# A change to a kernel

A Trainium2 kernel in raw Bass for eight cores. Each change is traced through the code before it is run; then its result is given, and at the end why.

## The inputs

From the reference program:

~~~python
D_MODEL = 1024
BATCH = 8
SEQ = 2048
DEPTH = 1
GRID_W = 64
MIX_WIDTH = D_MODEL
FOURIER_WIDTH = MIX_WIDTH // 2
N_FOURIER_GROUPS = 4
FG_DIM = FOURIER_WIDTH // N_FOURIER_GROUPS
NA_WIDTH = MIX_WIDTH - FOURIER_WIDTH
HEAD_DIM = 64
NA_HEADS = NA_WIDTH // HEAD_DIM
WIN_R_MAX = 8
WIN_C = 16
IN_COLS = FOURIER_WIDTH + 3 * NA_WIDTH
D_FF = 2816
CONV_W = 3
N_MOD = 6
EPS = 1e-6
NEG_INF = -1e30
kernel_name = "hybrid_fourier_natten_convffn_adaln"
def setup_inputs(seed: int = 0) -> dict:
    key = jax.random.key(seed)
    ks = jax.random.split(key, 20)
    L, D = DEPTH, D_MODEL
    nrm = jax.random.normal
    return {
        "x": nrm(ks[0], (BATCH, SEQ, D), jnp.float32),
        "c": nrm(ks[1], (BATCH, D), jnp.float32),
        "w_ada": nrm(ks[2], (L, D, N_MOD * D), jnp.float32) * (0.5 * D ** -0.5),
        "b_ada": nrm(ks[3], (L, N_MOD * D), jnp.float32) * 0.02,
        "g_mix": 1.0 + 0.02 * nrm(ks[4], (L, D), jnp.float32),
        "w_in": nrm(ks[5], (L, D, IN_COLS), jnp.float32) * D ** -0.5,
        "w_four": nrm(ks[6], (L, N_FOURIER_GROUPS, FG_DIM, FG_DIM), jnp.float32) * FG_DIM ** -0.5,
        "rpb": nrm(ks[7], (L, NA_HEADS, 2 * WIN_R_MAX - 1, 2 * WIN_C - 1), jnp.float32) * 0.1,
        "g_four_out": 1.0 + 0.02 * nrm(ks[8], (L, FOURIER_WIDTH), jnp.float32),
        "g_na_out": 1.0 + 0.02 * nrm(ks[9], (L, NA_WIDTH), jnp.float32),
        "w_out": nrm(ks[10], (L, MIX_WIDTH, D), jnp.float32) * MIX_WIDTH ** -0.5,
        "g_ffn": 1.0 + 0.02 * nrm(ks[11], (L, D), jnp.float32),
        "w_up": nrm(ks[12], (L, D, 2 * D_FF), jnp.float32) * D ** -0.5,
        "conv_w": nrm(ks[13], (L, CONV_W, 2 * D_FF), jnp.float32) * CONV_W ** -0.5,
        "conv_b": nrm(ks[14], (L, 2 * D_FF), jnp.float32) * 0.02,
        "w_down": nrm(ks[15], (L, D_FF, D), jnp.float32) * D_FF ** -0.5,
        "g_final": 1.0 + 0.02 * nrm(ks[16], (D,), jnp.float32),
    }
~~~

## The kernel

This version passes the check below. Parts that the changes do not touch are left out, as marked.

~~~python
import math
from contextlib import ExitStack
import numpy as np
import ml_dtypes
import concourse.bass as bass
import concourse.mybir as mybir
from concourse.bass_utils import run_bass_kernel_spmd
F32 = mybir.dt.float32
BF16 = mybir.dt.bfloat16
AF = mybir.ActivationFunctionType
ALU = mybir.AluOpType
D = 1024
S = 2048
NT = 16
DFF = 2816
NFC = 22
EPS = 1e-6
ENGS = ("pe", "act", "dve", "pool", "sp")
TAIL = {"pe": 150.0, "act": 180.0, "dve": 150.0, "pool": 200.0, "sp": 50.0}
DMA_RATE = 270.0
DMA_LAT = 2300.0
DMA_ISSUE = {"sp": 450.0, "pool": 650.0, "act": 450.0}
DMA_FLIGHT = 2600000
class Bank:
    __slots__ = ("n", "pool", "phys", "left", "ops", "done_at", "members", "after")
    def __init__(self, n, pool):
        self.n = n
        self.pool = pool
        self.phys = None
        self.left = 0
        self.ops = []
        self.members = []
        self.after = ()
        self.done_at = 0.0
# ... lines 35 to 37 left out
class Prog:
    G = 64
    def __init__(self, small_end):
        self.ops = []
        self.w = {}
        self.r = {}
        self.base = {}
        self.small_end = small_end
        self.cls = 0.0
        self.dma_last = {}
        self.tag = ""
# ... lines 49 to 85 left out
    def add(self, engs, fn, dur, reads=(), writes=(), banks=(), keys_r=(), keys_w=(), dma=None, nbytes=0, prio=None, tag=None):
        op = Op()
        op.idx = len(self.ops)
        op.engs = (engs,) if isinstance(engs, str) else tuple(engs)
        op.fn = fn
        op.dur = dur
        op.prio = (self.cls if prio is None else prio, op.idx)
        op.preds = {}
        op.succs = []
        op.banks = []
        op.dma = dma
        op.nbytes = nbytes
        op.signal = False
        op.start = None
        op.tag = tag or self.tag
        rset, wset = set(), set()
        for a in reads:
            rset |= self.reg(a)
        for a in writes:
            wset |= self.reg(a)
        rset |= set(("k", k) for k in keys_r)
        wset |= set(("k", k) for k in keys_w)
        def dep(d, raw):
            if d is None or d is op:
                return
            op.preds[d] = op.preds.get(d, False) or raw
        for g in rset:
            dep(self.w.get(g), True)
        for g in wset:
            dep(self.w.get(g), False)
            for d in self.r.get(g, ()):
                dep(d, False)
        for b, i in banks:
            if b not in op.banks:
                op.banks.append(b)
                b.left += 1
                b.members.append(op)
            for q in (range(b.n) if i is None else ((i,) if isinstance(i, int) else i)):
                g = ("b", id(b), q)
                dep(self.w.get(g), True)
                self.w[g] = op
        for g in rset:
            self.r.setdefault(g, set()).add(op)
        for g in wset:
            self.w[g] = op
            self.r[g] = set()
        if dma is not None:
            dep(self.dma_last.get(dma), True)
            self.dma_last[dma] = op
        self.ops.append(op)
        return op
# ... lines 137 to 150 left out
        def gate(op):
            t = op.nbytes
            for d in reversed(flight):
                t += d.nbytes
                if t > DMA_FLIGHT:
                    return d
            return None
        def push(op):
            for e in op.engs:
                cand[e].append(op)
# ... lines 161 to 269 left out
    def emit(self, nc, final_groups):
# ... lines 271 to 313 left out
        with ExitStack() as st:
            esem = {e: st.enter_context(nc.semaphore("s_" + e)) for e in ENGS}
            dsem = {g: st.enter_context(nc.semaphore("d_" + g)) for g in cnt}
# ... lines 317 to 341 left out
            def _(eng):
                run("pe", eng)
            @block.scalar
            def _(eng):
                run("act", eng)
            @block.vector
            def _(eng):
                run("dve", eng)
            @block.gpsimd
            def _(eng):
                run("pool", eng)
            @block.sync
            def _(eng):
                run("sp", eng)
def mm_ns(n, m=128):
    return max(n / 2.4 + 2.5, 56.0 if m > 64 else 30.0)
def act_ns(n, psum, ptr=0, accum=False):
    return n / 1.2 + (50 if psum else 93) + 93 * ptr + (93 if accum else 0)
def dve_ns(n, mode=1.0, ptr=0):
    return n / (0.96 * mode) + 65 + 61 * ptr
def _rs(r):
    return min(max(r - 4, 0), 24)
U_SLOTS = (1, 2, -2, 3, 4, 5, 6, 7)
# ... lines 365 to 367 left out
    kc = p % 64
# ... lines 369 to 405 left out
_CONST = None
def _layout_inputs(inp):
    global _CONST
    if _CONST is None:
        _CONST = _host_constants()
    f32 = np.float32
    def bc(v):
        return np.ascontiguousarray(np.broadcast_to(np.asarray(v, f32)[None, :], (128, v.shape[0])))
    def col(v, nch):
        return np.asarray(v, f32).reshape(nch, 128).T
# ... lines 416 to 425 left out
    w_in = np.asarray(inp["w_in"][0], f32)
    wi = np.zeros((16, 128, 1024), f32)
    cols = [1024 + 128 * j for j in range(4)] + [512 + 128 * j for j in range(4)] + [128 * j for j in range(4)]
    for j, c0 in enumerate(cols):
# ... lines 430 to 433 left out
    colp = np.concatenate(
        [col(b_ada[1024 * b:1024 * (b + 1)], 8) for b in (1, 0, 4, 3)]
        + [col(inp["g_mix"][0], 8), col(inp["g_ffn"][0], 8), col(inp["g_four_out"][0], 4), col(inp["g_na_out"][0], 4),
           np.asarray(inp["conv_w"][0], f32).reshape(3, 44, 128).transpose(2, 0, 1).reshape(128, 132),
           col(inp["conv_b"][0], 44)], axis=1)
# ... lines 439 to 459 left out
def build_nc():
    nc = bass.Bass("TRN2", target_bir_lowering=False)
    def din(name, shape, dt=F32):
        return nc.dram_tensor(name, shape, dt, kind="ExternalInput").ap()
    x = din("x", [S, D])
    ccol = din("ccol", [128, 8])
    w_ada = din("w_ada", [6, 4, 128, 8, 256])
# ... lines 467 to 469 left out
    w_in = din("w_in", [16, 128, 1024])
# ... lines 471 to 474 left out
    colp_d = din("colp", [128, 232])
# ... lines 476 to 478 left out
    y_out = nc.dram_tensor("y", [S, D], F32, kind="ExternalOutput").ap()
    x2_d = nc.dram_tensor("x2s", [S, D], F32, kind="Internal").ap()
    K = 1024
    BASE = nc.sbuf_base + (-nc.sbuf_base) % 64
    P = Prog(BASE + 3200)
    st = ExitStack()
    def T(name, off, shape, dt):
        n = int(np.prod(shape[1:])) * (2 if dt == BF16 else 4)
        assert BASE + off + n <= 229368, (name, off, n)
        t = nc.alloc_sbuf_tensor_at(name, list(shape), dt, offset=BASE + off)
        P.base[t.name] = BASE + off
        return t[:]
    with st:
        ps = st.enter_context(nc.psum_tensor("ps", [128, 8, 512], F32))
        pos = [0]
        def small(name, shape, dt):
            n = int(np.prod(shape[1:])) * (2 if dt == BF16 else 4)
            t = T(name, pos[0], shape, dt)
            pos[0] += n + (-n) % 32
            return t
        ctab = small("ctab_s", [128, 514], BF16)
        colp = small("colp_s", [128, 232], F32)
# ... lines 501 to 503 left out
        epsb = small("epsb", [128, 1], F32)
        G1 = small("G1", [128, 8], F32)
        G2 = small("G2", [128, 8], F32)
        sh1 = small("sh1", [128, 8], BF16)
        sh2 = small("sh2", [128, 8], F32)
        bcol = small("bcol", [128, 12], F32)
        ss = small("ss", [128, 5, 16], F32)
        rstd = small("rstd", [128, 5, 16], F32)
        rden = small("rden", [128, 4, 4], F32)
        ue5 = small("ue5", [128, 4], BF16)
# ... lines 514 to 521 left out
        gmix = colp[:, 32:40]
# ... lines 523 to 527 left out
        win = T("win", R0, [128, 12, 8, 128], BF16)
        winv = T("winv", R0 + 24 * K, [128, 8, 512], BF16)
        hT2 = T("hT2", R0, [128, 8, S], BF16)
        ftab = T("ftab_s", R0, [128, 4, 4, 512], BF16)
        PQ = T("PQ", R0 + 16 * K, [128, 4, 4, 512], BF16)
        R1 = R0 + 32 * K
        hT = [T(f"hT{i}", R1 + i * 8 * K, [128, 8, 512], BF16) for i in range(2)]
        ue = T("ue", R1, [128, 4, 1024], BF16)
        fy = [T(f"fy{i}", R1 + o * K, [128, 512], F32) for i, o in enumerate((12, 14, 0, 2))]
        yfb = [T(f"yfb{i}", R1 + 4 * K + i * K, [128, 512], BF16) for i in range(4)]
# ... lines 538 to 540 left out
        R2 = R1 + 16 * K
        pT = [T(f"pT{i}", R2 + i * 2 * K, [128, 2, 4, 128], BF16) for i in range(3)]
        pX = [T(f"pX{i}", R2 + 6 * K + i * 2 * K, [128, 2, 4, 2, 64], BF16) for i in range(2)]
        peX = [T(f"peX{i}", R2 + 10 * K + i * K, [128, 512], BF16) for i in range(2)]
        NWUP = 6
        wup = [T(f"wup{i}", R2 + i * 2 * K, [128, 8, 128], BF16) for i in range(NWUP)]
        raw = [T(f"raw{i}", R2 + 12 * K + i * 2 * K, [128, 1024], BF16) for i in range(2)]
        gt1 = T("gt1", R2 + 12 * K, [128, D], F32)
        sgm = T("sgm", R2 + 12 * K, [128, S], BF16)
        R3 = R2 + 16 * K
        U = T("U", R3, [128, 4, 2, 8, 128], BF16)
        UX = T("UX", R3 + 16 * K, [128, 512], BF16)
        Q0 = R3 + 17 * K
        mst = [T(f"mst{i}", o_, [128, 8, 256], F32) for i, o_ in enumerate((R3, R3 + 8 * K, Q0 + 32 * K, Q0 + 40 * K))]
        qT = T("qT", Q0, [128, NT, 4, 128], BF16)
        yna = T("yna", Q0, [128, NT, 4, 128], BF16)
        kT = T("kT", Q0 + 32 * K, [128, 4, S], BF16)
        Vx = T("Vx", Q0 + 48 * K, [128, NT, 8, 65], BF16)
# ... lines 559 to 563 left out
        R4 = R3 + 88 * K
        assert O0 + 6 * K <= R4
        uT = T("uT", R4, [128, 4, S], BF16)
        yfT = T("yfT", R4, [128, 4, S], BF16)
        wd = T("wd", R4, [128, NFC, D], BF16)
        NSTG = 4
        stg = [T(f"stg{i}", R4 + 16 * K + i * 4 * K, [128, 1024], F32) for i in range(NSTG)]
        stb = [T(f"stb{i}", R4 + 16 * K + i * 4 * K, [128, 8, 256], BF16) for i in range(NSTG)]
        xs = [T(f"xs{i}", R4 + 32 * K + i * 4 * K, [128, D], F32) for i in range(3)]
        wo = T("wo", R4 + 16 * K, [128, 8, 1024], BF16)
        NXR = 7
        xr = [T(f"xr{i}", (R1 if i < 4 else R4 + 16 * K) + i * 4 * K, [128, D], F32) for i in range(NXR)]
        gt2 = T("gt2", R4 + 44 * K, [128, D], F32)
        bv = T("bv", R4 + 44 * K, [128, 512], F32)
        xn = [T(f"xn{i}", R4 + 48 * K + i * 2 * K, [128, D], BF16) for i in range(2)]
        gfin = T("gfin_s", R4 + 48 * K, [128, D], F32)
        AB = T("AB", R4 + 48 * K, [128, 2, 4, 128], BF16)
        wf = T("wf", R4 + 50 * K, [128, 4, 128], BF16)
        p512 = T("p512", R4 + 51 * K, [128, 512], BF16)
        NXD = 4
# ... lines 584 to 586 left out
        SB_ = [0, 2]
        FB_ = [4, 5, 6, 7]
        MB_ = [0, 4]
        DB_ = [0, 1, 2, 3, 4, 5, 6, 7]
        def V(b, i, lo, hi, p0=0, p1=128):
            return ps[p0:p1, b.phys + i, lo:hi]
        def Vb(b, i=0):
            return ps[:, b.phys + i, :].bitcast(BF16)
        def dma(q, out, in_, sem, nbytes, reads=(), writes=(), keys_r=(), keys_w=(), tag="dma", prio=None):
            sem = sem + ("w" if q == "pool" else "")
            P.add(q, lambda e: e.dma_start(out=out, in_=in_), 0, reads=reads, writes=writes, keys_r=keys_r, keys_w=keys_w,
                  dma=sem, nbytes=nbytes, prio=prio, tag=tag)
        def load(q, out, in_, sem, nbytes, tag="load", **kw):
            dma(q, out, in_, sem, nbytes, writes=[out], tag=tag, **kw)
        def mms(banks, items, tag, dur=None, extra_r=()):
            rd = []
            t = 0.0
            for of, l, r, s0, s1 in items:
                rd += [l, r]
                n = int(np.prod([d[1] for d in list(r.ap)[1:]]))
                m = int(np.prod([d[1] for d in list(l.ap)[1:]]))
                t += mm_ns(n, m)
            def fn(e):
                return [e.matmul(of(), lhsT=l, rhs=r, start=s0, stop=s1) for of, l, r, s0, s1 in items]
            return P.add("pe", fn, dur or t, reads=rd, banks=banks, tag=tag)
        def trs(banks, items, tag):
            def fn(e):
                return [e.transpose(out=of(), in_=i, identity=ident) for of, i in items]
            return P.add("pe", fn, 60.0 * len(items), reads=[i for _, i in items] + [ident], banks=banks, tag=tag)
        def nfree(ap):
            return int(np.prod([d[1] for d in list(ap.ap)[1:]]))
        def ACT(out, in_, func, n, scale=None, bias=None, accum=None, banks=(), reads=None, writes=None, tag="act", psum_out=False):
            kw = {}
            ptr = 0
            rd = [] if callable(in_) else [in_]
            wr = [out]
            for nm, v in (("scale", scale), ("bias", bias)):
                if v is not None:
                    kw[nm] = v
                    if not isinstance(v, float):
                        rd.append(v)
                        ptr += 1
            if accum is not None:
                kw["accum_out"] = accum
                wr.append(accum)
            return P.add("act", lambda e: e.activation(out=out, in_=(in_() if callable(in_) else in_), func=func, **kw),
                         act_ns(n, callable(in_), ptr, accum is not None), reads=rd, writes=wr, banks=banks, tag=tag)
        def TT(eng, out, in0, in1, op, n, mode=1.0, banks=(), tag="tt"):
            rd = [a for a in (in0, in1) if not callable(a)]
            d = dve_ns(n, mode) if eng == "dve" else n * 2.2 / 1.2 + 100
            return P.add(eng, lambda e: e.tensor_tensor(out=out, in0=in0() if callable(in0) else in0,
                                                        in1=in1() if callable(in1) else in1, op=op),
                         d, reads=rd, writes=[out], banks=banks, tag=tag)
        def STT(out, in0, s, in1, op0, op1, n, banks=(), tag="stt"):
            rd = [a for a in (in0, in1) if not callable(a)] + ([] if isinstance(s, float) else [s])
            return P.add("dve", lambda e: e.scalar_tensor_tensor(out=out, in0=in0() if callable(in0) else in0, scalar=s,
                                                                 in1=in1() if callable(in1) else in1, op0=op0, op1=op1),
                         dve_ns(n, 1.0, 0 if isinstance(s, float) else 1), reads=rd, writes=[out], banks=banks, tag=tag)
        def TS(out, in0, s1, op0, n, mode=1.0, s2=None, op1=None, banks=(), tag="ts"):
            rd = ([] if callable(in0) else [in0]) + [s for s in (s1, s2) if s is not None and not isinstance(s, float) and not callable(s)]
            def fn(e):
                kw = dict(scalar1=s1() if callable(s1) else s1, scalar2=s2, op0=op0)
                if op1 is not None:
                    kw["op1"] = op1
                return e.tensor_scalar(out=out, in0=in0() if callable(in0) else in0, **kw)
            return P.add("dve", fn, dve_ns(n, mode, sum(not isinstance(v, float) for v in (s1, s2) if v is not None)), reads=rd, writes=[out],
                         banks=banks, tag=tag)
        def EVAC(out, in_, n, banks, mode=1.0, scale=None, bias=None, tag="evac", engs=("act", "dve")):
            rd = [s for s in (scale, bias) if s is not None and not isinstance(s, float)]
            ptr = len(rd)
            picked = {}
            def fn(e):
                src = in_()
                if op.eng == "act":
                    if scale is None and bias is None:
                        return e.activation(out=out, in_=src, func=AF.Copy)
                    kw = {}
                    if scale is not None:
                        kw["scale"] = scale
                    if bias is not None:
                        kw["bias"] = bias
                    return e.activation(out=out, in_=src, func=AF.Identity, **kw)
                if scale is None and bias is None:
                    return e.tensor_copy(out=out, in_=src)
                if scale is None:
                    return e.tensor_scalar(out=out, in0=src, scalar1=bias, scalar2=None, op0=ALU.add)
                return e.tensor_scalar(out=out, in0=src, scalar1=scale, scalar2=bias, op0=ALU.mult, op1=ALU.add)
            op = P.add(engs, fn, {"act": act_ns(n, True, ptr), "dve": dve_ns(n, mode, ptr)}, reads=rd, writes=[out], banks=banks, tag=tag)
            return op
        def MEMSET(eng, ap, val, n, tag="memset"):
            return P.add(eng, lambda e: e.memset(ap, val), n * 0.9 + 100, writes=[ap], tag=tag)
        def CP(eng, out, in_, n, mode=1.0, banks=(), tag="copy"):
            rd = [] if callable(in_) else [in_]
            if eng == "act":
                return ACT(out, in_, AF.Copy, n, banks=banks, tag=tag)
            return P.add(eng, lambda e: e.tensor_copy(out=out, in_=in_() if callable(in_) else in_), dve_ns(n, mode),
                         reads=rd, writes=[out], banks=banks, tag=tag)
        def SCALE(out, in_, r_, n, tag):
            def fn(e):
                if op.eng == "act":
                    return e.activation(out=out, in_=in_, func=AF.Copy, scale=r_)
                return e.tensor_scalar(out=out, in0=in_, scalar1=r_, scalar2=None, op0=ALU.mult)
            op = P.add(("dve", "act"), fn, {"act": act_ns(n, False, 1), "dve": dve_ns(n, 2.0, 1)}, reads=[in_, r_], writes=[out], tag=tag)
            return op
        def rms(sidx, i, n):
            s_ = ss[:, sidx, i:i + 1]
            r_ = rstd[:, sidx, i:i + 1]
            ACT(r_, s_, AF.Ln, 1, scale=1.0 / n, bias=epsb, tag="ln")
            ACT(r_, r_, AF.Exp, 1, scale=-0.5, tag="rexp")
            return r_
        P.cls = 0.0
        load("sp", ccs, ccol, "c0", 4096)
        load("sp", ctab, ctab_d, "c1", 131072)
        load("sp", colp, colp_d, "c2", 118784)
        MEMSET("dve", epsb, EPS, 1)
        ACT(cse, ccs, AF.Exp, 8, scale=-1.0, tag="silu_c")
        TS(cse, cse, 1.0, ALU.add, 8, tag="silu_c")
        P.add("dve", lambda e: e.reciprocal(out=cse, in_=cse), 80, reads=[cse], writes=[cse], tag="silu_c")
        TT("dve", cs, ccs, cse, ALU.mult, 8, tag="silu_c")
        nstg = [0]
        def next_stg():
            k = nstg[0] % NSTG
            nstg[0] += 1
            return k
        def norm1(i):
            c0 = P.cls
            P.cls = min(c0, 0.45)
            norm1_(i, c0)
            P.cls = c0
        def norm1_(i, c0):
            xt = xs[i % 3]
            xh = xn[i % 2]
            load("sp", xt, x[i * 128:(i + 1) * 128, :], f"xs{i % 3}", 524288, tag="x", prio=c0)
            ACT(xh, xt, AF.Square, D, accum=ss[:, 0, i:i + 1], tag="sq1")
            r_ = rms(0, i, D)
            SCALE(xh, xt, r_, D, tag="xn1")
            b = Bank(1, FB_)
            trs([(b, None)], [((lambda c=c: Vb(b)[:, c * 128:(c + 1) * 128]), xh[:, c * 128:(c + 1) * 128]) for c in range(8)], "tr1")
            EVAC(hT[(i // 4) % 2][:, :, (i % 4) * 128:(i % 4 + 1) * 128], lambda: Vb(b).rearrange("p (c t) -> p c t", c=8), D,
                 [(b, None)], mode=2.0, tag="hT_ev")
        def mod_load(blk, q):
            k = next_stg()
            load("pool", stb[k], w_ada[blk, q], f"stg{k}", 1048576, tag="wada", prio=1.05)
            return stb[k]
        def mod_load32(blk, q):
            n = nmw[0]
            nmw[0] += 1
            st_ = mst[n % 4]
            k = next_stg()
            load("sp", st_, w_ada[blk, q], f"mst{n % 4}", 1048576, tag="wada")
            CP("act", stb[k][:, 0:4, :], st_[:, 0:4, :], 1024, tag="wada_cast")
            CP("dve", stb[k][:, 4:8, :], st_[:, 4:8, :], 1024, mode=2.0, tag="wada_cast")
            return stb[k]
        nmw = [0]
        def mod_col(blk, fin, ld=None):
            for q in range(4):
                w = (ld or mod_load)(blk, q)
                b = Bank(1, FB_)
                mms([(b, None)], [((lambda oc=oc, b=b: V(b, 0, oc, oc + 1)), w[:, kc, oc * 128:(oc + 1) * 128], cs[:, kc:kc + 1], kc == 0, kc == 7)
                                  for oc in range(2) for kc in range(8)], "mod")
                fin(b, slice(2 * q, 2 * q + 2))
        def fin_scale(dst, blk, gsrc):
            def f(b, s_):
                STT(dst[:, s_], lambda: V(b, 0, 0, 2), 1.0, bada[blk][:, s_], ALU.add, ALU.add, 2, banks=[(b, None)], tag="mod_fin")
                TT("dve", dst[:, s_], dst[:, s_], gsrc[:, s_], ALU.mult, 2, tag="mod_fin")
            return f
        def fin_shift(dst, blk):
            def f(b, s_):
                TT("dve", dst[:, s_], lambda: V(b, 0, 0, 2), bada[blk][:, s_], ALU.add, 2, banks=[(b, None)], tag="mod_fin")
            return f
        def mod_row(blk, dst, bsrc, sem):
            load("sp", dst, bsrc, sem, 524288, tag="brow")
            for q in range(4):
                w = mod_load(blk, q)
                b = Bank(1, FB_)
                mms([(b, None)], [((lambda b=b: V(b, 0, 0, 256)), cs[:, kc:kc + 1].broadcast_to([128, 128]), w[:, kc, :], kc == 0, kc == 7)
                                  for kc in range(8)], "mod")
                d_ = dst[:, q * 256:(q + 1) * 256]
                TT("dve", d_, (lambda b=b: V(b, 0, 0, 256)), d_, ALU.add, 256, banks=[(b, None)], tag="mod_fin")
        norm1(0)
        norm1(1)
        mod_col(1, fin_scale(G1, 1, gmix), mod_load32)
        norm1(2)
        norm1(3)
        mod_col(0, fin_shift(sh1, 0), mod_load32)
        for i in range(2):
            MEMSET("dve", pX[i], 0.0, 1024)
        MEMSET("dve", Vx[:, :, :, 64:65], 1.0, 128)
        nraw = [0]
        def piece_prep(j):
            k = next_stg()
            load("sp", stg[k], w_in[j], f"stg{k}", 524288, tag="w_in")
            r = raw[nraw[0] % 2]
            nraw[0] += 1
            if j < 12:
                dst = win[:, j, :, :]
                TT("dve", dst, stg[k].rearrange("p (c n) -> p c n", c=8), G1.unsqueeze(2).broadcast_to([128, 8, 128]), ALU.mult, 1024,
                   tag="w_in_sc")
            else:
                c0 = 2 * (j - 12)
                TT("dve", winv[:, c0:c0 + 2, :], stg[k].rearrange("p (c n) -> p c n", c=2),
                   G1[:, c0:c0 + 2].unsqueeze(2).broadcast_to([128, 2, 512]), ALU.mult, 1024, tag="w_in_sc")
            CP("act", r, stg[k], 1024, tag="w_in_raw")
            return r
        def bias_col(j, r):
            b = Bank(1, FB_)
            r3 = r.rearrange("p (c n) -> p c n", c=8)
            mms([(b, None)], [((lambda: V(b, 0, 0, 1)), r3[:, kc, :], sh1[:, kc:kc + 1], kc == 0, kc == 7) for kc in range(8)], "bias")
            TS(bcol[:, j:j + 1], lambda: V(b, 0, 0, 1), 0.125 if 4 <= j < 8 else 1.0, ALU.mult, 1, banks=[(b, None)], tag="bias_fin")
        def fm_group(tb, j):
            b = Bank(1, FB_)
            h = hT[tb % 2]
            mms([(b, None)], [((lambda: V(b, 0, 0, 512)), win[:, j, kc, :], h[:, kc, :], kc == 0, kc == 7) for kc in range(8)], f"inproj")
            c0 = P.cls
            P.cls = 0.45
            fm_evac(tb, j, b)
            P.cls = c0
        def fm_evac(tb, j, b):
            ts_ = slice(tb * 512, (tb + 1) * 512)
            bc_ = bcol[:, j:j + 1]
            if j < 4:
                EVAC(kT[:, j, ts_], lambda: V(b, 0, 0, 512), 512, [(b, None)], bias=bc_, tag="k_ev")
            elif j < 8:
                EVAC(qT[:, 4 * tb:4 * tb + 4, j - 4, :], lambda: V(b, 0, 0, 512).rearrange("p (t q) -> p t q", t=4), 512,
                     [(b, None)], scale=0.125, bias=bc_, tag="q_ev")
            else:
                EVAC(uT[:, j - 8, ts_], lambda: V(b, 0, 0, 512), 512, [(b, None)], bias=bc_, tag="u_ev")
        def v_group(tb, t):
            b = Bank(1, FB_)
            h = hT[tb % 2]
            mms([(b, None)], [((lambda: V(b, 0, 0, 512)), h[:, kc, t * 128:(t + 1) * 128], winv[:, kc, :], kc == 0, kc == 7)
                              for kc in range(8)], f"inproj")
            c0 = P.cls
            P.cls = 0.45
            TT("dve", Vx[:, 4 * tb + t, :, 0:64], lambda: V(b, 0, 0, 512).rearrange("p (h d) -> p h d", h=8),
               bv.rearrange("p (h d) -> p h d", h=8), ALU.add, 512, banks=[(b, None)], tag="v_ev")
            P.cls = c0
        P.cls = 1.0
        for j in list(range(8)):
            r = piece_prep(j)
            bias_col(j, r)
            for tb in range(2):
                if tb == 1 and j < 4:
                    norm1(4 + j)
            fm_group(0, j)
        b = Bank(1, FB_)
        for j in range(12, 16):
            r = piece_prep(j)
            r3 = r.rearrange("p (c n) -> p c n", c=2)
            for kk in range(2):
                kc = 2 * (j - 12) + kk
                mms([(b, None)], [((lambda b=b: V(b, 0, 0, 512)), sh1[:, kc:kc + 1].broadcast_to([128, 128]), r3[:, kk, :], kc == 0, kc == 7)],
                    "bias")
        CP("dve", bv, (lambda b=b: V(b, 0, 0, 512)), 512, banks=[(b, None)], tag="bias_fin")
        for t in range(4):
            v_group(0, t)
        for j in range(8):
            fm_group(1, j)
        for t in range(4):
            v_group(1, t)
        for k9 in range(9):
            k = next_stg()
            if k9 < 8:
                load("sp", stg[k], utab_d[k9], f"stg{k}", 524288, tag="utab")
                ACT(U[:, k9 // 2, k9 % 2, :, :].rearrange("p m n -> p (m n)"), stg[k], AF.Exp, 1024, tag="utab_exp")
            else:
                load("sp", stg[k][:, 0:512], utab_d[8][:, 0:512], f"stg{k}", 262144, tag="utab")
                ACT(UX, stg[k][:, 0:512], AF.Exp, 512, tag="utab_exp")
        for j in range(8, 12):
            r = piece_prep(j)
            bias_col(j, r)
            for tb in range(2):
                fm_group(tb, j)
        nun = [0]
        nho = [0]
        SLOT = {m: k for k, m in enumerate(U_SLOTS)}
# ... lines 863 to 923 left out
            bt = Bank(1, FB_)
            trs([(bt, None)], [((lambda c=c: Vb(bt)[:, c * 128:(c + 1) * 128]), ob[:, c * 128:(c + 1) * 128]) for c in range(4)], "tro")
            EVAC(yna[:, i, :, :].rearrange("p c t -> p (c t)"), lambda: Vb(bt)[:, 0:512], 512, [(bt, None)], mode=2.0, tag="yna_ev")
        def inproj(tb, part):
            P.cls = 1.0
            if part == 0:
                for i in range(4):
                    norm1(4 * tb + i)
                for j in range(8):
                    fm_group(tb, j)
                for t in range(4):
                    v_group(tb, t)
            else:
                for j in range(8, 12):
                    fm_group(tb, j)
        def attention(tiles):
            P.cls = 0.5
            for i in tiles:
                attn_tile(i)
        attention(range(0, 2))
        P.cls = 0.2
        mod_row(2, gt1, bgt1_d, "bgt1")
        attention(range(2, 6))
        inproj(2, 0)
        inproj(2, 1)
        P.cls = 0.2
        mod_col(4, fin_scale(G2, 4, gffn))
        mod_col(3, fin_shift(sh2, 3))
        attention(range(6, 10))
        inproj(3, 1) if False else None
        P.cls = 1.0
        for i in range(4):
            norm1(12 + i)
        for j in list(range(8, 12)) + list(range(8)):
            fm_group(3, j)
        for t in range(4):
            v_group(3, t)
        P.cls = 0.2
# ... lines 962 to 971 left out
        P.cls = 0.3
# ... lines 973 to 986 left out
        def fold(f, g, tt_):
            src = uT[:, g, 1024 + 512 * f:1536 + 512 * f] if f < 2 else ue[:, g, 512 * (f - 2):512 * (f - 1)]
            return src[:, tt_ * 128:(tt_ + 1) * 128]
        b = Bank(1, FB_)
        mms([(b, None)], [((lambda g=g, b=b: V(b, 0, g * 128, (g + 1) * 128, 0, 1)), ue5[:, g:g + 1], AB[:, 0, g, :], True, True) for g in range(4)],
            "p512")
        CP("dve", p512[0:1, :], (lambda b=b: V(b, 0, 0, 512, 0, 1)), 512, banks=[(b, None)], tag="p512_ev")
        for f in (0, 2, 1, 3):
            for tt_ in range(4):
                b = Bank(1, FB_)
                mms([(b, None)], [((lambda g=g, b=b: V(b, 0, g * 128, (g + 1) * 128)), fold(f, g, tt_), AB[:, f // 2, g, :], True, True)
# ... lines 998 to 1001 left out
        nss = [0]
        def four_tile(par, kt):
# ... lines 1004 to 1016 left out
            for sg in range(2):
                y = fy[nfy[0] % 4]
                nfy[0] += 1
                TT("dve", y, lambda: V(ba, 0, 0, 512), fb_, ALU.subtract if sg == 0 else ALU.add, 512, banks=[(ba, None)], tag="fy")
                if par == 0 and kt == 0 and sg == 1:
                    b1 = Bank(1, FB_)
                    mms([(b1, None)], [((lambda: V(b1, 0, 0, 512, 0, 1)), altc, PQ[:, 0, t, :], t == 0, False) for t in range(4)]
                        + [((lambda: V(b1, 0, 0, 512, 0, 1)), e0c, p512, False, True)], "dft")
# ... lines 1025 to 1027 left out
                n_ = nss[0]
                nss[0] += 1
                ACT(yb, y, AF.Square, 512, accum=ss[:, 2, n_:n_ + 1], tag="sqf")
                r_ = rms(2, n_, 512)
                SCALE(yb, y, r_, 512, tag="yfb")
                ys.append(yb)
            bt = Bank(1, FB_)
            trs([(bt, None)], [((lambda c=c: Vb(bt)[:, c * 128:(c + 1) * 128]), ys[c // 4][:, (c % 4) * 128:(c % 4 + 1) * 128]) for c in range(8)],
                "trf")
# ... lines 1037 to 1045 left out
        for kt in range(4):
            for par in range(2):
                four_tile(par, kt)
        P.cls = 0.4
# ... lines 1050 to 1053 left out
        P.cls = 2.0
        XSLOT = (5, 6, 0, 1, 2, 3, 4, 5, 6, 0, 1, 2, 3, 4, 5, 6)
# ... lines 1056 to 1070 left out
        def norm2(tg):
            for cp in range(4):
                b = Bank(1, FB_)
                last_tr2[:] = [trs([(b, None)], [((lambda kk=kk, t=t, b=b: Vb(b)[:, kk * 512 + t * 128:kk * 512 + (t + 1) * 128]),
                                   xn2[(4 * tg + t) % 8][:, (2 * cp + kk) * 128:(2 * cp + kk + 1) * 128])
                                  for t in range(4) for kk in range(2)], "tr2")] + last_tr2[:3]
                for kk in range(2):
                    kc = 2 * cp + kk
                    EVAC(hT2[:, kc, tg * 512:(tg + 1) * 512], lambda kk=kk, b=b: Vb(b)[:, kk * 512:(kk + 1) * 512], 512, [(b, None)],
                         mode=2.0, scale=G2[:, kc:kc + 1], bias=sh2[:, kc:kc + 1], tag="h2_ev")
# ... lines 1081 to 1084 left out
        P.cls = 3.0
# ... lines 1086 to 1125 left out
        P.cls = 3.5
# ... lines 1127 to 1137 left out
        P.cls = 4.0
# ... lines 1139 to 1158 left out
        P.emit(nc, final_groups=[f"yo{i}" for i in range(NXD)])
    build_nc.prog = P
    return nc
_NC_CACHE = None
def kernel(**inputs):
    global _NC_CACHE
    inp = {k: np.asarray(v) for k, v in inputs.items()}
    maps = _layout_inputs(inp)
    if _NC_CACHE is None:
        _NC_CACHE = build_nc()
    nc = _NC_CACHE
    res = run_bass_kernel_spmd(nc, maps, core_ids=list(range(8)))
    return np.stack([np.asarray(res.results[b]["y"], dtype=np.float32) for b in range(8)], axis=0)
~~~

## The check

Each version is built for the chip and then run in the instruction-level simulator with its race detector on. The run must end, and the outputs must be finite and agree with the reference within bounds. A version can fail by a data race, a semaphore race, a deadlock, NaN or inf, wrong values, a read of memory that it has not written, or a refusal by the build. The simulator fills memory that was never written with NaN and refuses most reads of bytes that still belong to an earlier tile.

## Change 1, to the kernel above

~~~diff
--- before.py
+++ after.py
@@ -507,6 +507,7 @@
         sh1 = small("sh1", [128, 8], BF16)
         sh2 = small("sh2", [128, 8], F32)
         bcol = small("bcol", [128, 12], F32)
+        bub = small("bub", [128, 4], BF16)
         ss = small("ss", [128, 5, 16], F32)
         rstd = small("rstd", [128, 5, 16], F32)
         rden = small("rden", [128, 4, 4], F32)
@@ -531,7 +532,7 @@
         ftab = T("ftab_s", R0, [128, 4, 4, 512], BF16)
         PQ = T("PQ", R0 + 16 * K, [128, 4, 4, 512], BF16)
         R1 = R0 + 32 * K
-        hT = [T(f"hT{i}", R1 + i * 8 * K, [128, 8, 512], BF16) for i in range(2)]
+        hT = [T(f"hT{i}", o_, [128, 8, 512], BF16) for i, o_ in enumerate((R1, R1 + 8 * K, R1 + 49 * K + 16 * K))]
         ue = T("ue", R1, [128, 4, 1024], BF16)
         fy = [T(f"fy{i}", R1 + o * K, [128, 512], F32) for i, o in enumerate((12, 14, 0, 2))]
         yfb = [T(f"yfb{i}", R1 + 4 * K + i * K, [128, 512], BF16) for i in range(4)]
@@ -544,14 +545,13 @@
         peX = [T(f"peX{i}", R2 + 10 * K + i * K, [128, 512], BF16) for i in range(2)]
         NWUP = 6
         wup = [T(f"wup{i}", R2 + i * 2 * K, [128, 8, 128], BF16) for i in range(NWUP)]
-        raw = [T(f"raw{i}", R2 + 12 * K + i * 2 * K, [128, 1024], BF16) for i in range(2)]
         gt1 = T("gt1", R2 + 12 * K, [128, D], F32)
         sgm = T("sgm", R2 + 12 * K, [128, S], BF16)
         R3 = R2 + 16 * K
         U = T("U", R3, [128, 4, 2, 8, 128], BF16)
         UX = T("UX", R3 + 16 * K, [128, 512], BF16)
         Q0 = R3 + 17 * K
-        mst = [T(f"mst{i}", o_, [128, 8, 256], F32) for i, o_ in enumerate((R3, R3 + 8 * K, Q0 + 32 * K, Q0 + 40 * K))]
+        mst = [T(f"mst{i}", o_, [128, 8, 256], F32) for i, o_ in enumerate((R3, R3 + 8 * K, Q0, Q0 + 8 * K))]
         qT = T("qT", Q0, [128, NT, 4, 128], BF16)
         yna = T("yna", Q0, [128, NT, 4, 128], BF16)
         kT = T("kT", Q0 + 32 * K, [128, 4, S], BF16)
@@ -566,17 +566,20 @@
         uT = T("uT", R4, [128, 4, S], BF16)
         yfT = T("yfT", R4, [128, 4, S], BF16)
         wd = T("wd", R4, [128, NFC, D], BF16)
-        NSTG = 4
+        NSTG = 3
         stg = [T(f"stg{i}", R4 + 16 * K + i * 4 * K, [128, 1024], F32) for i in range(NSTG)]
         stb = [T(f"stb{i}", R4 + 16 * K + i * 4 * K, [128, 8, 256], BF16) for i in range(NSTG)]
-        xs = [T(f"xs{i}", R4 + 32 * K + i * 4 * K, [128, D], F32) for i in range(3)]
+        xs = [T(f"xs{i}", o_, [128, D], F32) for i, o_ in enumerate(
+            [R4 + 32 * K + i * 4 * K for i in range(3)] + [R4 + 28 * K] + [Q0 + 48 * K + i * 4 * K for i in range(4)])]
         wo = T("wo", R4 + 16 * K, [128, 8, 1024], BF16)
         NXR = 7
         xr = [T(f"xr{i}", (R1 if i < 4 else R4 + 16 * K) + i * 4 * K, [128, D], F32) for i in range(NXR)]
         gt2 = T("gt2", R4 + 44 * K, [128, D], F32)
         bv = T("bv", R4 + 44 * K, [128, 512], F32)
-        xn = [T(f"xn{i}", R4 + 48 * K + i * 2 * K, [128, D], BF16) for i in range(2)]
+        xn = [T(f"xn{i}", o_, [128, D], BF16) for i, o_ in enumerate(
+            [Q0 + 24 * K + i * 2 * K for i in range(4)] + [R4 + 48 * K, R4 + 50 * K, R2 + 12 * K, R2 + 14 * K])]
         gfin = T("gfin_s", R4 + 48 * K, [128, D], F32)
+        brow0 = T("brow0", R4 + 44 * K + 2 * K, [128, 512], F32)
         AB = T("AB", R4 + 48 * K, [128, 2, 4, 128], BF16)
         wf = T("wf", R4 + 50 * K, [128, 4, 128], BF16)
         p512 = T("p512", R4 + 51 * K, [128, 512], BF16)
@@ -670,6 +673,8 @@
                     return e.tensor_copy(out=out, in_=src)
                 if scale is None:
                     return e.tensor_scalar(out=out, in0=src, scalar1=bias, scalar2=None, op0=ALU.add)
+                if bias is None:
+                    return e.tensor_scalar(out=out, in0=src, scalar1=scale, scalar2=None, op0=ALU.mult)
                 return e.tensor_scalar(out=out, in0=src, scalar1=scale, scalar2=bias, op0=ALU.mult, op1=ALU.add)
             op = P.add(engs, fn, {"act": act_ns(n, True, ptr), "dve": dve_ns(n, mode, ptr)}, reads=rd, writes=[out], banks=banks, tag=tag)
             return op
@@ -688,16 +693,15 @@
                 return e.tensor_scalar(out=out, in0=in_, scalar1=r_, scalar2=None, op0=ALU.mult)
             op = P.add(("dve", "act"), fn, {"act": act_ns(n, False, 1), "dve": dve_ns(n, 2.0, 1)}, reads=[in_, r_], writes=[out], tag=tag)
             return op
-        def rms(sidx, i, n):
-            s_ = ss[:, sidx, i:i + 1]
-            r_ = rstd[:, sidx, i:i + 1]
-            ACT(r_, s_, AF.Ln, 1, scale=1.0 / n, bias=epsb, tag="ln")
-            ACT(r_, r_, AF.Exp, 1, scale=-0.5, tag="rexp")
+        def rms(sidx, i, n, m=1):
+            s_ = ss[:, sidx, i:i + m]
+            r_ = rstd[:, sidx, i:i + m]
+            ACT(r_, s_, AF.Ln, m, scale=1.0 / n, bias=epsb, tag="ln")
+            ACT(r_, r_, AF.Exp, m, scale=-0.5, tag="rexp")
             return r_
         P.cls = 0.0
         load("sp", ccs, ccol, "c0", 4096)
         load("sp", ctab, ctab_d, "c1", 131072)
-        load("sp", colp, colp_d, "c2", 118784)
         MEMSET("dve", epsb, EPS, 1)
         ACT(cse, ccs, AF.Exp, 8, scale=-1.0, tag="silu_c")
         TS(cse, cse, 1.0, ALU.add, 8, tag="silu_c")
@@ -708,22 +712,38 @@
             k = nstg[0] % NSTG
             nstg[0] += 1
             return k
-        def norm1(i):
+        def norm1(tb, prio):
             c0 = P.cls
             P.cls = min(c0, 0.45)
-            norm1_(i, c0)
+            hats = []
+            for t in range(4):
+                i = 4 * tb + t
+                k = t + 4 if tb == 1 else t
+                xt = xs[k]
+                xh = xn[i % 8]
+                load("sp", xt, x[i * 128:(i + 1) * 128, :], f"xs{k}", 524288, tag="x", prio=prio)
+                ACT(xh, xt, AF.Square, D, accum=ss[:, 0, i:i + 1], tag="sq1")
+                hats.append((xt, xh))
+            r_ = rms(0, 4 * tb, D, 4)
+            for t, (xt, xh) in enumerate(hats):
+                SCALE(xh, xt, r_[:, t:t + 1], D, tag="xn1")
+            evs = []
+            for cp in range(4):
+                b = Bank(1, FB_)
+                trs([(b, None)], [((lambda kk=kk, t=t, b=b: Vb(b)[:, kk * 512 + t * 128:kk * 512 + (t + 1) * 128]),
+                                   hats[t][1][:, (2 * cp + kk) * 128:(2 * cp + kk + 1) * 128]) for t in range(4) for kk in range(2)], "tr1")
+                evs.append((cp, b))
             P.cls = c0
-        def norm1_(i, c0):
-            xt = xs[i % 3]
-            xh = xn[i % 2]
-            load("sp", xt, x[i * 128:(i + 1) * 128, :], f"xs{i % 3}", 524288, tag="x", prio=c0)
-            ACT(xh, xt, AF.Square, D, accum=ss[:, 0, i:i + 1], tag="sq1")
-            r_ = rms(0, i, D)
-            SCALE(xh, xt, r_, D, tag="xn1")
-            b = Bank(1, FB_)
-            trs([(b, None)], [((lambda c=c: Vb(b)[:, c * 128:(c + 1) * 128]), xh[:, c * 128:(c + 1) * 128]) for c in range(8)], "tr1")
-            EVAC(hT[(i // 4) % 2][:, :, (i % 4) * 128:(i % 4 + 1) * 128], lambda: Vb(b).rearrange("p (c t) -> p c t", c=8), D,
-                 [(b, None)], mode=2.0, tag="hT_ev")
+            return lambda: norm1_ev(tb, evs)
+        def norm1_ev(tb, evs):
+            c0 = P.cls
+            P.cls = min(c0, 0.45)
+            for cp, b in evs:
+                for kk in range(2):
+                    kc = 2 * cp + kk
+                    EVAC(hT[tb % 3][:, kc, :], lambda kk=kk, b=b: Vb(b)[:, kk * 512:(kk + 1) * 512], 512, [(b, None)],
+                         mode=2.0, scale=G1[:, kc:kc + 1], tag="hT_ev")
+            P.cls = c0
         def mod_load(blk, q):
             k = next_stg()
             load("pool", stb[k], w_ada[blk, q], f"stg{k}", 1048576, tag="wada", prio=1.05)
@@ -733,15 +753,15 @@
             nmw[0] += 1
             st_ = mst[n % 4]
             k = next_stg()
-            load("sp", st_, w_ada[blk, q], f"mst{n % 4}", 1048576, tag="wada")
+            load("sp", st_, w_ada[blk, q], f"mst{n % 4}", 1048576, tag="wada", prio=0.0)
             CP("act", stb[k][:, 0:4, :], st_[:, 0:4, :], 1024, tag="wada_cast")
             CP("dve", stb[k][:, 4:8, :], st_[:, 4:8, :], 1024, mode=2.0, tag="wada_cast")
             return stb[k]
         nmw = [0]
-        def mod_col(blk, fin, ld=None):
+        def mod_col(blk, fin, ld=None, pool=FB_):
             for q in range(4):
                 w = (ld or mod_load)(blk, q)
-                b = Bank(1, FB_)
+                b = Bank(1, pool)
                 mms([(b, None)], [((lambda oc=oc, b=b: V(b, 0, oc, oc + 1)), w[:, kc, oc * 128:(oc + 1) * 128], cs[:, kc:kc + 1], kc == 0, kc == 7)
                                   for oc in range(2) for kc in range(8)], "mod")
                 fin(b, slice(2 * q, 2 * q + 2))
@@ -763,39 +783,19 @@
                                   for kc in range(8)], "mod")
                 d_ = dst[:, q * 256:(q + 1) * 256]
                 TT("dve", d_, (lambda b=b: V(b, 0, 0, 256)), d_, ALU.add, 256, banks=[(b, None)], tag="mod_fin")
-        norm1(0)
-        norm1(1)
-        mod_col(1, fin_scale(G1, 1, gmix), mod_load32)
-        norm1(2)
-        norm1(3)
-        mod_col(0, fin_shift(sh1, 0), mod_load32)
-        for i in range(2):
-            MEMSET("dve", pX[i], 0.0, 1024)
-        MEMSET("dve", Vx[:, :, :, 64:65], 1.0, 128)
-        nraw = [0]
-        def piece_prep(j):
-            k = next_stg()
-            load("sp", stg[k], w_in[j], f"stg{k}", 524288, tag="w_in")
-            r = raw[nraw[0] % 2]
-            nraw[0] += 1
-            if j < 12:
-                dst = win[:, j, :, :]
-                TT("dve", dst, stg[k].rearrange("p (c n) -> p c n", c=8), G1.unsqueeze(2).broadcast_to([128, 8, 128]), ALU.mult, 1024,
-                   tag="w_in_sc")
+        def piece(j):
+            dst = win[:, j, :, :].rearrange("p c n -> p (c n)") if j < 12 else winv[:, 2 * (j - 12):2 * (j - 12) + 2, :].rearrange("p c n -> p (c n)")
+            load("pool", dst, w_in[j], f"win{j % 4}", 524288, tag="w_in", prio=0.0)
+        def bias_col(j):
+            b = Bank(1, FB_)
+            mms([(b, None)], [((lambda: V(b, 0, 0, 1)), win[:, j, kc, :], sh1[:, kc:kc + 1], kc == 0, kc == 7) for kc in range(8)], "bias")
+            if j < 8:
+                TS(bcol[:, j:j + 1], lambda: V(b, 0, 0, 1), 0.125, ALU.mult, 1, banks=[(b, None)], tag="bias_fin")
             else:
-                c0 = 2 * (j - 12)
-                TT("dve", winv[:, c0:c0 + 2, :], stg[k].rearrange("p (c n) -> p c n", c=2),
-                   G1[:, c0:c0 + 2].unsqueeze(2).broadcast_to([128, 2, 512]), ALU.mult, 1024, tag="w_in_sc")
-            CP("act", r, stg[k], 1024, tag="w_in_raw")
-            return r
-        def bias_col(j, r):
-            b = Bank(1, FB_)
-            r3 = r.rearrange("p (c n) -> p c n", c=8)
-            mms([(b, None)], [((lambda: V(b, 0, 0, 1)), r3[:, kc, :], sh1[:, kc:kc + 1], kc == 0, kc == 7) for kc in range(8)], "bias")
-            TS(bcol[:, j:j + 1], lambda: V(b, 0, 0, 1), 0.125 if 4 <= j < 8 else 1.0, ALU.mult, 1, banks=[(b, None)], tag="bias_fin")
+                TS(bub[:, j - 8:j - 7], lambda: V(b, 0, 0, 1), float(S), ALU.mult, 1, banks=[(b, None)], tag="bias_fin")
         def fm_group(tb, j):
             b = Bank(1, FB_)
-            h = hT[tb % 2]
+            h = hT[tb % 3]
             mms([(b, None)], [((lambda: V(b, 0, 0, 512)), win[:, j, kc, :], h[:, kc, :], kc == 0, kc == 7) for kc in range(8)], f"inproj")
             c0 = P.cls
             P.cls = 0.45
@@ -805,15 +805,15 @@
             ts_ = slice(tb * 512, (tb + 1) * 512)
             bc_ = bcol[:, j:j + 1]
             if j < 4:
-                EVAC(kT[:, j, ts_], lambda: V(b, 0, 0, 512), 512, [(b, None)], bias=bc_, tag="k_ev")
+                EVAC(kT[:, j, ts_], lambda: V(b, 0, 0, 512), 512, [(b, None)], tag="k_ev")
             elif j < 8:
                 EVAC(qT[:, 4 * tb:4 * tb + 4, j - 4, :], lambda: V(b, 0, 0, 512).rearrange("p (t q) -> p t q", t=4), 512,
                      [(b, None)], scale=0.125, bias=bc_, tag="q_ev")
             else:
-                EVAC(uT[:, j - 8, ts_], lambda: V(b, 0, 0, 512), 512, [(b, None)], bias=bc_, tag="u_ev")
+                EVAC(uT[:, j - 8, ts_], lambda: V(b, 0, 0, 512), 512, [(b, None)], tag="u_ev")
         def v_group(tb, t):
             b = Bank(1, FB_)
-            h = hT[tb % 2]
+            h = hT[tb % 3]
             mms([(b, None)], [((lambda: V(b, 0, 0, 512)), h[:, kc, t * 128:(t + 1) * 128], winv[:, kc, :], kc == 0, kc == 7)
                               for kc in range(8)], f"inproj")
             c0 = P.cls
@@ -821,29 +821,45 @@
             TT("dve", Vx[:, 4 * tb + t, :, 0:64], lambda: V(b, 0, 0, 512).rearrange("p (h d) -> p h d", h=8),
                bv.rearrange("p (h d) -> p h d", h=8), ALU.add, 512, banks=[(b, None)], tag="v_ev")
             P.cls = c0
+        ev0 = norm1(0, 0.0)
+        load("sp", colp, colp_d, "c2", 118784)
+        mod_col(1, fin_scale(G1, 1, gmix), mod_load32, [0, 1, 2, 3])
+        ev0()
         P.cls = 1.0
-        for j in list(range(8)):
-            r = piece_prep(j)
-            bias_col(j, r)
+        for j in range(4):
+            piece(j)
+        norm1(1, 0.0)()
+        for j in range(8, 12):
+            piece(j)
+        norm1(2, 0.0)()
+        P.cls = 0.0
+        mod_col(0, fin_shift(sh1, 0), mod_load32)
+        for i in range(2):
+            MEMSET("dve", pX[i], 0.0, 1024)
+        P.cls = 1.0
+        for j in list(range(4, 8)) + list(range(12, 16)):
+            piece(j)
+        for tb in range(2):
+            for j in range(4):
+                fm_group(tb, j)
+        for j in range(8, 12):
             for tb in range(2):
-                if tb == 1 and j < 4:
-                    norm1(4 + j)
-            fm_group(0, j)
+                fm_group(tb, j)
+        for j in list(range(4)) + list(range(8, 12)):
+            fm_group(2, j)
+        for j in range(4, 8):
+            bias_col(j)
+            for tb in range(3):
+                fm_group(tb, j)
         b = Bank(1, FB_)
-        for j in range(12, 16):
-            r = piece_prep(j)
-            r3 = r.rearrange("p (c n) -> p c n", c=2)
-            for kk in range(2):
-                kc = 2 * (j - 12) + kk
-                mms([(b, None)], [((lambda b=b: V(b, 0, 0, 512)), sh1[:, kc:kc + 1].broadcast_to([128, 128]), r3[:, kk, :], kc == 0, kc == 7)],
-                    "bias")
+        mms([(b, None)], [((lambda b=b: V(b, 0, 0, 512)), sh1[:, kc:kc + 1].broadcast_to([128, 128]), winv[:, kc, :], kc == 0, kc == 7)
+                          for kc in range(8)], "bias")
         CP("dve", bv, (lambda b=b: V(b, 0, 0, 512)), 512, banks=[(b, None)], tag="bias_fin")
-        for t in range(4):
-            v_group(0, t)
-        for j in range(8):
-            fm_group(1, j)
-        for t in range(4):
-            v_group(1, t)
+        MEMSET("dve", Vx[:, :, :, 64:65], 1.0, 128)
+        for tb in range(3):
+            for t in range(4):
+                v_group(tb, t)
+        P.cls = 0.45
         for k9 in range(9):
             k = next_stg()
             if k9 < 8:
@@ -852,11 +868,9 @@
             else:
                 load("sp", stg[k][:, 0:512], utab_d[8][:, 0:512], f"stg{k}", 262144, tag="utab")
                 ACT(UX, stg[k][:, 0:512], AF.Exp, 512, tag="utab_exp")
+        P.cls = 1.0
         for j in range(8, 12):
-            r = piece_prep(j)
-            bias_col(j, r)
-            for tb in range(2):
-                fm_group(tb, j)
+            bias_col(j)
         nun = [0]
         nho = [0]
         SLOT = {m: k for k, m in enumerate(U_SLOTS)}
@@ -924,36 +938,19 @@
             bt = Bank(1, FB_)
             trs([(bt, None)], [((lambda c=c: Vb(bt)[:, c * 128:(c + 1) * 128]), ob[:, c * 128:(c + 1) * 128]) for c in range(4)], "tro")
             EVAC(yna[:, i, :, :].rearrange("p c t -> p (c t)"), lambda: Vb(bt)[:, 0:512], 512, [(bt, None)], mode=2.0, tag="yna_ev")
-        def inproj(tb, part):
-            P.cls = 1.0
-            if part == 0:
-                for i in range(4):
-                    norm1(4 * tb + i)
-                for j in range(8):
-                    fm_group(tb, j)
-                for t in range(4):
-                    v_group(tb, t)
-            else:
-                for j in range(8, 12):
-                    fm_group(tb, j)
         def attention(tiles):
             P.cls = 0.5
             for i in tiles:
                 attn_tile(i)
-        attention(range(0, 2))
+        attention(range(0, 6))
+        P.cls = 1.0
+        norm1(3, 0.5)()
         P.cls = 0.2
         mod_row(2, gt1, bgt1_d, "bgt1")
-        attention(range(2, 6))
-        inproj(2, 0)
-        inproj(2, 1)
-        P.cls = 0.2
         mod_col(4, fin_scale(G2, 4, gffn))
         mod_col(3, fin_shift(sh2, 3))
         attention(range(6, 10))
-        inproj(3, 1) if False else None
         P.cls = 1.0
-        for i in range(4):
-            norm1(12 + i)
         for j in list(range(8, 12)) + list(range(8)):
             fm_group(3, j)
         for t in range(4):
@@ -991,6 +988,10 @@
         mms([(b, None)], [((lambda g=g, b=b: V(b, 0, g * 128, (g + 1) * 128, 0, 1)), ue5[:, g:g + 1], AB[:, 0, g, :], True, True) for g in range(4)],
             "p512")
         CP("dve", p512[0:1, :], (lambda b=b: V(b, 0, 0, 512, 0, 1)), 512, banks=[(b, None)], tag="p512_ev")
+        b = Bank(1, FB_)
+        mms([(b, None)], [((lambda g=g, b=b: V(b, 0, g * 128, (g + 1) * 128, 0, 1)), bub[:, g:g + 1], AB[:, 0, g, :], True, True) for g in range(4)],
+            "brow0")
+        CP("dve", brow0[0:1, :], (lambda b=b: V(b, 0, 0, 512, 0, 1)), 512, banks=[(b, None)], tag="brow0_ev")
         for f in (0, 2, 1, 3):
             for tt_ in range(4):
                 b = Bank(1, FB_)
@@ -1018,6 +1019,8 @@
                 y = fy[nfy[0] % 4]
                 nfy[0] += 1
                 TT("dve", y, lambda: V(ba, 0, 0, 512), fb_, ALU.subtract if sg == 0 else ALU.add, 512, banks=[(ba, None)], tag="fy")
+                if par == 0 and kt == 0 and sg == 0:
+                    TT("dve", y[0:1, :], y[0:1, :], brow0[0:1, :], ALU.add, 512, tag="fy0")
                 if par == 0 and kt == 0 and sg == 1:
                     b1 = Bank(1, FB_)
                     mms([(b1, None)], [((lambda: V(b1, 0, 0, 512, 0, 1)), altc, PQ[:, 0, t, :], t == 0, False) for t in range(4)]
@@ -1028,9 +1031,11 @@
                 n_ = nss[0]
                 nss[0] += 1
                 ACT(yb, y, AF.Square, 512, accum=ss[:, 2, n_:n_ + 1], tag="sqf")
-                r_ = rms(2, n_, 512)
-                SCALE(yb, y, r_, 512, tag="yfb")
-                ys.append(yb)
+                ys.append((yb, y))
+            r_ = rms(2, nss[0] - 2, 512, 2)
+            for sg in range(2):
+                SCALE(ys[sg][0], ys[sg][1], r_[:, sg:sg + 1], 512, tag="yfb")
+            ys = [yb for yb, _ in ys]
             bt = Bank(1, FB_)
             trs([(bt, None)], [((lambda c=c: Vb(bt)[:, c * 128:(c + 1) * 128]), ys[c // 4][:, (c % 4) * 128:(c % 4 + 1) * 128]) for c in range(8)],
                 "trf")
~~~

### Trace

1. Diff in order.
- `bub`: [128,4] BF16, 32 B in the small area.
- `hT`: third entry at R1+65K = Q0+16K. `raw` removed. `mst[2:4]` moved to Q0 and Q0+8K. `NSTG` 4→3.
- `xs`: 8 slots (R4+32/36/40K, R4+28K, Q0+48..64K). `xn`: 8 slots (Q0+24..32K, R4+48/50K, R2+12/14K). `brow0` at R4+46K.
- `EVAC` gains a scale-only form, and `rms` a width m.
- `norm1` handles a block of four tiles, split into transposes and evacuation scaled by G1.
- `mod_col` gets a bank pool. `piece` loads w_in with a cast on pool. The k and u biases are dropped, and u's returns as `brow0`.
- Program order of blocks and attention changes. `four_tile` batches two rms calls.

2. Layout of the third hT. R3 = R1+32K and Q0 = R1+49K, so hT[2] fills Q0+16K..Q0+24K. qT is 16·4·128·2 = 16K at Q0, ending at Q0+16K. xn[0..3] fill Q0+24K..32K, and kT starts at Q0+32K. The three live side by side. tb=3 uses hT[0], and its writes follow the block 0 reads through tracked regions.

3. Names of those tensors. The comprehension is `T(f"hT{i}", o_, ...)` with i = 0, 1, 2, so the third is named "hT2". A line above stands `hT2 = T("hT2", R0, [128, 8, S], BF16)`. Before the change i stopped at 1 and no clash existed. `T` passes the name straight to `nc.alloc_sbuf_tensor_at(name, ...)`, then stores `P.base[t.name] = BASE + off`. Two tensors of different shapes and addresses now ask for one name. Elsewhere the file keeps on-chip names apart from DRAM ones: "ctab_s", "colp_s" beside `din("colp", ...)`. A build that keeps names unique as declared stops here. The Trainium skill does not say how the allocator treats a repeat, so the point stays open until the ending.

4. If the name were accepted unchanged, what would follow? `P.base["hT2"]` would hold Q0+16K, the later value. The `h2_ev` writes go physically to R0..R0+32K, where ftab and PQ lie, while a table lookup by name would book them at Q0+16K..Q0+48K. The WAR edge from the `dft` reads of PQ to `h2_ev` would be lost. `reg` is left out, so its use of this table is inferred from `P.base` alone. Only if the allocator made `t.name` distinct would both entries survive.

5. Other new names: "xs3".."xs7", "xn2".."xn7", "bub", "brow0". The list `xn2` read in norm2 is declared in lines left out, so whether its names meet "xn2" cannot be told.

6. xs and xn lifetimes. Block 0 uses xs[0..3] and xn[0..3]; block 1 xs[4..7] and xn[4..7]; block 2 again xs[0..3] and xn[0..3]; block 3 xs[0..3] and xn[4..7]. xs[3] is at R4+28K, and stg[2] ends at R4+28K: disjoint. xs[4..7] lie under Vx, whose ones MEMSET now comes after `norm1(1, 0.0)()` in program order, so `self.r` gives it WAR edges. xn[6] and xn[7] share R2+12K with gt1, and `mod_row(2, gt1, ...)` follows norm1(3), so it waits for the transposes. The old raw bytes have no other user.

7. Banks and deadlock. norm1(0) issues four transpose groups in FB_ (banks 4..7), and their evacuation needs G1. G1 comes from `mod_col(1, ..., [0, 1, 2, 3])`, so its matmuls do not need the held banks. The transposes of block 1 may hold banks 4..7 too, yet they wait only on G1. mod_col(0) in FB_ feeds nothing G1 needs. No cycle shows; `place` is left out.

8. Transposes: 8 × 128 bf16 columns = 2048 B, one bank. Each group writes kk·512 + t·128, and the evacuation reads kk·512..+512 in token order: correct. The DVE scale-only `tensor_scalar` has one PSUM input and an fp32 [P,1] scalar, and writes bf16 to SBUF: legal.

9. Weight load: `dst` [128,1024] BF16 from fp32 w_in[j], issued on pool. The Trainium skill's DMA page allows a cast only from GpSimd, which this is. The sums become (x̂·G1)@W + sh1@W, matching the old form. colp loads after the block 0 squares but before `fin_scale` reads gmix.

10. Bias algebra. Dropping k's bias adds a per-query constant to the scores, which softmax cancels. For u, a constant b contributes S·b at frequency 0 and zero elsewhere. bub = 2048·b, and brow0 = bub@AB[:,0]. It goes to row 0 of par 0, kt 0, sg 0; sg 1 row 0 is the alternating-sign frequency built with `altc`. Normalisation in the tables is not printed, though p512 uses AB the same way. bcol[0:4] and [8:12] are unwritten and no longer read.

11. brow0 occupies R4+46K..48K, above bv (R4+44K..46K) and inside gt2. If gt2 were filled before `brow0_ev`, its upper half would be lost in partition 0; the gt2 fill is in left-out lines, so no fault is taken from it.

12. four_tile: nss goes 0→2, `rms(2, 0, 512, 2)`; last 14→16 with index 14, inside ss's 16. Both y and yb pairs fit the four slots each. The fy0 add has both SBUF inputs at partition 0, so the same quadrant.

13. Small area: growth is 32 B, and the total includes unseen lines, so it cannot be formed. mst at Q0 is read by casts before qT is written, and edges cover that.

14. Weighing. Arithmetic, lifetimes and banks hold up where printed. What remains is the repeated "hT2". It is met during construction, before any instruction exists, and would be ranked first. If tolerated under one name, a lost WAR on R0 is possible; if made distinct, the version could pass. The forecast is a refusal at the second allocation, with real doubt because the allocator's rule is not shown.

Verdict before the run: the build refuses it (chance of passing: 42 in 100).

### Result

The version passed the check.

## Why change 1 passed

A near version read memory that it had not written, or went out of bounds:

~~~text
RuntimeError: Attempt to read data for sbuf tensor G1_49 (id: 12) accessed memory that's uninitialized
~~~

From that version to this one:

~~~diff
--- before.py
+++ after.py
@@ -728,8 +728,16 @@
             for t, (xt, xh) in enumerate(hats):
                 SCALE(xh, xt, r_[:, t:t + 1], D, tag="xn1")
+            evs = []
             for cp in range(4):
                 b = Bank(1, FB_)
                 trs([(b, None)], [((lambda kk=kk, t=t, b=b: Vb(b)[:, kk * 512 + t * 128:kk * 512 + (t + 1) * 128]),
                                    hats[t][1][:, (2 * cp + kk) * 128:(2 * cp + kk + 1) * 128]) for t in range(4) for kk in range(2)], "tr1")
+                evs.append((cp, b))
+            P.cls = c0
+            return lambda: norm1_ev(tb, evs)
+        def norm1_ev(tb, evs):
+            c0 = P.cls
+            P.cls = min(c0, 0.45)
+            for cp, b in evs:
                 for kk in range(2):
                     kc = 2 * cp + kk
@@ -814,14 +822,15 @@
                bv.rearrange("p (h d) -> p h d", h=8), ALU.add, 512, banks=[(b, None)], tag="v_ev")
             P.cls = c0
-        norm1(0, 0.0)
+        ev0 = norm1(0, 0.0)
         load("sp", colp, colp_d, "c2", 118784)
         mod_col(1, fin_scale(G1, 1, gmix), mod_load32, [0, 1, 2, 3])
+        ev0()
         P.cls = 1.0
         for j in range(4):
             piece(j)
-        norm1(1, 0.0)
+        norm1(1, 0.0)()
         for j in range(8, 12):
             piece(j)
-        norm1(2, 0.0)
+        norm1(2, 0.0)()
         P.cls = 0.0
         mod_col(0, fin_shift(sh1, 0), mod_load32)
@@ -936,5 +945,5 @@
         attention(range(0, 6))
         P.cls = 1.0
-        norm1(3, 0.5)
+        norm1(3, 0.5)()
         P.cls = 0.2
         mod_row(2, gt1, bgt1_d, "bgt1")
~~~

The weak point is the new `scale=G1[:, kc:kc + 1]` in the `hT_ev` evacuation. `P.add` builds edges only from operations already added: `dep(self.w.get(g), True)` finds nothing when no writer is recorded, and a writer added later would order itself after the read, not before it.

Block 0 is added before `mod_col(1, fin_scale(G1, 1, gmix), mod_load32, [0, 1, 2, 3])`. The version holds because `ev0 = norm1(0, 0.0)` adds only loads, squares, the `rms` steps, scaling and transposes, and `ev0()` stands after that `mod_col`. Each evacuation thus gets a RAW edge to the `mod_fin` that last wrote G1. Blocks 1, 2 and 3 come later, so `norm1(tb, prio)()` is safe at once.

In the near version the evacuation stood inside `norm1`, and `norm1(0, 0.0)` preceded the `mod_col`. The message names G1 (`G1_49`) as uninitialized; it names no instruction, but the lines that differ move only the `hT_ev` evacuations, and only block 0's stood before the writer of G1. The rule comes from the code of `add`, and the message fits it.

Splitting also leaves block 0's four banks waiting in 4 to 7 for G1. The pool `[0, 1, 2, 3]` gives the G1 matmuls other banks. No run without that pool is shown.

On a chip. No chip run of this version is shown, and a pass in the simulator leaves that open.

The trace in hindsight. Step 3 went wrong and step 14 rested on it. The step read `nc.alloc_sbuf_tensor_at(name, ...)` as possibly refusing the second "hT2", and step 14 called a refusal the leading fault; the build accepted it. The printed code gave a hint: `T` records `P.base[t.name]`, not `P.base[name]`, which is what code does when the allocator may return another name. The near message's `G1_49` for `small("G1", ...)` points to added suffixes, likely unique ones. With distinct names, step 4's overwritten `P.base["hT2"]` does not arise.

Step 6 also ends with a false sentence: the old `raw` bytes at R2+12K..16K do have other users, namely `gt1`, `sgm` and the new `xn[6]` and `xn[7]`. The slip did not affect the forecast.

Step 7 came nearest to the real risk. It said the evacuation needs G1 and looked only for a bank cycle. It never asked whether `ev0()` is added after the writer of G1, which `dep(self.w.get(g), True)` makes the deciding question.

To carry over. When a change adds an operand to an operation in a kernel whose edges come from the order of `add` calls, check that the operand's writer is added before that reader, including where emission is deferred by a returned closure.
